# Retiming the expert tail: faster value dots, earlier reloads, a tile-wise finish for the last two value chunks, and an overlapped final norm

A Trainium2 kernel in raw Bass, reviewed for correctness before it was run.

## The reference

~~~python
import jax, jax.numpy as jnp
from jax import lax
import numpy as np
D_MODEL = 1024
BATCH = 1
SEQ = 512
DEPTH = 1
MEM_LEN = 256
EPS = 1e-6
POOL_WINDOWS = (2, 4, 8, 16)
POOL_GROUPS = len(POOL_WINDOWS)
POOL_GROUP_DIM = D_MODEL // 8
POOL_WIDTH = POOL_GROUPS * POOL_GROUP_DIM
MAX_WINDOW = max(POOL_WINDOWS)
SWA_HEAD_DIM = 64
SWA_HEADS = D_MODEL // SWA_HEAD_DIM
SWA_KV_HEADS = 2
SWA_GROUP = SWA_HEADS // SWA_KV_HEADS
SWA_WIDTH = SWA_HEADS * SWA_HEAD_DIM
SWA_KV_WIDTH = SWA_KV_HEADS * SWA_HEAD_DIM
WINDOW = 128
BLOCK = 128
ROPE_THETA = 10000.0
MEM_HEADS = 4
MEM_HEAD_DIM = D_MODEL // 8
MEM_WIDTH = MEM_HEADS * MEM_HEAD_DIM
N_BRANCHES = 3
IN_WIDTH = POOL_WIDTH + SWA_WIDTH + 2 * SWA_KV_WIDTH + MEM_WIDTH + N_BRANCHES * D_MODEL
PEER_HEADS = 8
N_KEYS = 128
N_EXPERTS = N_KEYS * N_KEYS
PEER_KEY_DIM = 256
PEER_HALF = PEER_KEY_DIM // 2
PEER_TOPK = 16
PEER_CHUNK = 128
NEG_INF = -1e30
kernel_name = "hybrid_pool_swa_mem_peer_block"
def rmsnorm(x, g):
    xf = x.astype(jnp.float32)
    y = xf * lax.rsqrt(jnp.mean(xf * xf, axis=-1, keepdims=True) + EPS)
    return (y * g.astype(jnp.float32)).astype(x.dtype)
def pool_mixer(u, w_pool, pool_scale):
    B, S, _ = u.shape
    uf = u.astype(jnp.float32)
    cs = jnp.pad(jnp.cumsum(uf, axis=1), ((0, 0), (MAX_WINDOW, 0), (0, 0)))
    t = jnp.arange(S)
    outs = []
    for gi, w in enumerate(POOL_WINDOWS):
        lo_c, hi_c = gi * POOL_GROUP_DIM, (gi + 1) * POOL_GROUP_DIM
        upper = cs[:, MAX_WINDOW:, lo_c:hi_c]
        lower = cs[:, MAX_WINDOW - w:MAX_WINDOW - w + S, lo_c:hi_c]
        cnt = jnp.minimum(t + 1, w).astype(jnp.float32)[None, :, None]
        outs.append((upper - lower) / cnt - uf[..., lo_c:hi_c])
    pooled = jnp.stack(outs, axis=2)
    mixed = jnp.einsum('bsgc,gcd->bsgd', pooled, w_pool.astype(jnp.float32))
    return (mixed.reshape(B, S, POOL_WIDTH) * pool_scale.astype(jnp.float32)).astype(u.dtype)
def rope(x, pos):
    half = x.shape[-1] // 2
    inv = ROPE_THETA ** (-jnp.arange(half, dtype=jnp.float32) / half)
    ang = pos.astype(jnp.float32)[..., None] * inv
    cos = jnp.cos(ang)[:, :, None, :]
    sin = jnp.sin(ang)[:, :, None, :]
    xf = x.astype(jnp.float32)
    x1, x2 = xf[..., :half], xf[..., half:]
    return jnp.concatenate([x1 * cos - x2 * sin, x2 * cos + x1 * sin], axis=-1).astype(x.dtype)
def swa_with_sinks(q, k, v, sinks):
    B, S = q.shape[0], q.shape[1]
    nb = S // BLOCK
    qb = q.reshape(B, nb, BLOCK, SWA_KV_HEADS, SWA_GROUP, SWA_HEAD_DIM)
    def band(a):
        ab = a.reshape(B, nb, BLOCK, SWA_KV_HEADS, SWA_HEAD_DIM)
        prev = jnp.pad(ab, ((0, 0), (1, 0), (0, 0), (0, 0), (0, 0)))[:, :-1]
        return jnp.concatenate([prev, ab], axis=2)
    kband, vband = band(k), band(v)
    s = jnp.einsum('bnqhgd,bnkhd->bnhgqk', qb.astype(jnp.float32), kband.astype(jnp.float32))
    s = s * (SWA_HEAD_DIM ** -0.5)
    qi = jnp.arange(BLOCK)[:, None] + BLOCK
    ki = jnp.arange(2 * BLOCK)[None, :]
    rel = qi - ki
    mask = (rel >= 0) & (rel < WINDOW)
    valid_prev = (jnp.arange(nb)[:, None, None] > 0) | (ki[None] >= BLOCK)
    mask = mask[None] & valid_prev
    s = jnp.where(mask[None, :, None, None], s, NEG_INF)
    sink = sinks.astype(jnp.float32).reshape(SWA_KV_HEADS, SWA_GROUP)[None, None, :, :, None, None]
    m = jnp.maximum(jnp.max(s, axis=-1, keepdims=True), sink)
    p = jnp.exp(s - m)
    p = p / (jnp.sum(p, axis=-1, keepdims=True) + jnp.exp(sink - m))
    o = jnp.einsum('bnhgqk,bnkhd->bnqhgd', p.astype(v.dtype), vband)
    return o.reshape(B, S, SWA_WIDTH)
def mem_attention(qm, mem_n, w_mem_kv):
    B, S, _ = qm.shape
    kv = mem_n @ w_mem_kv
    km, vm = jnp.split(kv, 2, axis=-1)
    M = mem_n.shape[1]
    q = qm.reshape(B, S, MEM_HEADS, MEM_HEAD_DIM)
    km = km.reshape(B, M, MEM_HEADS, MEM_HEAD_DIM)
    vm = vm.reshape(B, M, MEM_HEADS, MEM_HEAD_DIM)
    s = jnp.einsum('bshd,bmhd->bhsm', q.astype(jnp.float32), km.astype(jnp.float32))
    p = jax.nn.softmax(s * (MEM_HEAD_DIM ** -0.5), axis=-1)
    o = jnp.einsum('bhsm,bmhd->bshd', p.astype(vm.dtype), vm)
    return o.reshape(B, S, MEM_WIDTH)
def peer(h, w_q, sub_keys, expert_u, expert_v):
    B, S, D = h.shape
    T = B * S
    hf = h.reshape(T, D)
    q = (hf @ w_q).reshape(T, PEER_HEADS, 2, PEER_HALF)
    sc = jnp.einsum('thpc,hpnc->thpn', q.astype(jnp.float32), sub_keys.astype(jnp.float32))
    s_top, i_top = lax.top_k(sc, PEER_TOPK)
    cand = (s_top[:, :, 0, :, None] + s_top[:, :, 1, None, :]).reshape(T, PEER_HEADS, PEER_TOPK * PEER_TOPK)
    ids_cand = (i_top[:, :, 0, :, None] * N_KEYS + i_top[:, :, 1, None, :]).reshape(T, PEER_HEADS, PEER_TOPK * PEER_TOPK)
    s_fin, pos = lax.top_k(cand, PEER_TOPK)
    ids = jnp.take_along_axis(ids_cand, pos, axis=-1)
    gates = jax.nn.softmax(s_fin, axis=-1).astype(h.dtype)
    nc = T // PEER_CHUNK
    HK = PEER_HEADS * PEER_TOPK
    def expert_chunk(args):
        xc, idc, gc = args
        u = expert_u[idc]
        a = jax.nn.gelu(jnp.einsum('cd,ckd->ck', xc, u))
        vv = expert_v[idc]
        return jnp.einsum('ck,ckd->cd', gc * a, vv)
    y = lax.map(expert_chunk, (hf.reshape(nc, PEER_CHUNK, D),
                               ids.reshape(nc, PEER_CHUNK, HK),
                               gates.reshape(nc, PEER_CHUNK, HK)))
    return y.reshape(B, S, D)
def setup_inputs(seed: int = 0) -> dict:
    key = jax.random.key(seed)
    ks = jax.random.split(key, 24)
    L, D = DEPTH, D_MODEL
    nrm = jax.random.normal
    x = nrm(ks[0], (BATCH, SEQ, D), jnp.float32)
    mem = nrm(ks[1], (BATCH, MEM_LEN, D), jnp.float32)
    positions = (jnp.arange(SEQ, dtype=jnp.int32)[None, :]
                 + jax.random.randint(ks[2], (BATCH, 1), 0, 1024, dtype=jnp.int32))
    return {
        "x": x,
        "mem": mem,
        "positions": positions,
        "norm1_g": 1.0 + 0.05 * nrm(ks[3], (L, D), jnp.float32),
        "mem_norm_g": 1.0 + 0.05 * nrm(ks[4], (L, D), jnp.float32),
        "w_in": nrm(ks[5], (L, D, IN_WIDTH), jnp.float32) * D ** -0.5,
        "w_pool": nrm(ks[6], (L, POOL_GROUPS, POOL_GROUP_DIM, POOL_GROUP_DIM), jnp.float32) * POOL_GROUP_DIM ** -0.5,
        "pool_scale": 1.0 + 0.1 * nrm(ks[7], (L, POOL_WIDTH), jnp.float32),
        "attn_sinks": 0.5 * nrm(ks[8], (L, SWA_HEADS), jnp.float32),
        "w_mem_kv": nrm(ks[9], (L, D, 2 * MEM_WIDTH), jnp.float32) * D ** -0.5,
        "w_branch_pool": nrm(ks[10], (L, POOL_WIDTH, D), jnp.float32) * POOL_WIDTH ** -0.5,
        "w_branch_swa": nrm(ks[11], (L, SWA_WIDTH, D), jnp.float32) * SWA_WIDTH ** -0.5,
        "w_branch_mem": nrm(ks[12], (L, MEM_WIDTH, D), jnp.float32) * MEM_WIDTH ** -0.5,
        "w_out": nrm(ks[13], (L, D, D), jnp.float32) * D ** -0.5,
        "norm2_g": 1.0 + 0.05 * nrm(ks[14], (L, D), jnp.float32),
        "peer_w_q": nrm(ks[15], (L, D, PEER_HEADS * PEER_KEY_DIM), jnp.float32) * D ** -0.5,
        "peer_sub_keys": nrm(ks[16], (L, PEER_HEADS, 2, N_KEYS, PEER_HALF), jnp.float32) * PEER_HALF ** -0.5,
        "peer_u": nrm(ks[17], (L, N_EXPERTS, D), jnp.float32) * D ** -0.5,
        "peer_v": nrm(ks[18], (L, N_EXPERTS, D), jnp.float32) * 0.5,
        "final_norm_g": 1.0 + 0.05 * nrm(ks[19], (D,), jnp.float32),
    }
def reference(x, mem, positions, norm1_g, mem_norm_g, w_in, w_pool, pool_scale, attn_sinks,
              w_mem_kv, w_branch_pool, w_branch_swa, w_branch_mem, w_out, norm2_g,
              peer_w_q, peer_sub_keys, peer_u, peer_v, final_norm_g):
    B, S, D = x.shape
    splits = np.cumsum([POOL_WIDTH, SWA_WIDTH, SWA_KV_WIDTH, SWA_KV_WIDTH, MEM_WIDTH]).tolist()
    for l in range(DEPTH):
        h = rmsnorm(x, norm1_g[l])
        z = h @ w_in[l]
        u_pool, q, k, v, qm, gate_logits = jnp.split(z, splits, axis=-1)
        y_pool = pool_mixer(u_pool, w_pool[l], pool_scale[l])
        q = rope(q.reshape(B, S, SWA_HEADS, SWA_HEAD_DIM), positions)
        k = rope(k.reshape(B, S, SWA_KV_HEADS, SWA_HEAD_DIM), positions)
        v = v.reshape(B, S, SWA_KV_HEADS, SWA_HEAD_DIM)
        y_swa = swa_with_sinks(q, k, v, attn_sinks[l])
        y_mem = mem_attention(qm, rmsnorm(mem, mem_norm_g[l]), w_mem_kv[l])
        g = jax.nn.sigmoid(gate_logits.reshape(B, S, N_BRANCHES, D))
        merged = (g[:, :, 0] * (y_pool @ w_branch_pool[l])
                  + g[:, :, 1] * (y_swa @ w_branch_swa[l])
                  + g[:, :, 2] * (y_mem @ w_branch_mem[l]))
        x = x + merged @ w_out[l]
        h2 = rmsnorm(x, norm2_g[l])
        x = x + peer(h2, peer_w_q[l], peer_sub_keys[l], peer_u[l], peer_v[l])
    return rmsnorm(x, final_norm_g)
_drawn_inputs = setup_inputs
def setup_inputs(seed=0):
    import zlib
    import numpy as np
    out = dict(_drawn_inputs(seed))
    spreads = {}
    factors = {'mem_norm_g': 3.722, 'attn_sinks': 8.0}
    for name, (base, spread) in spreads.items():
        noise = np.random.default_rng([zlib.crc32(name.encode()), seed]).standard_normal(out[name].shape)
        drawn = base * np.exp(spread * noise) if base else spread * noise
        out[name] = __import__('jax').numpy.asarray(drawn.astype(out[name].dtype))
    for name, factor in factors.items():
        out[name] = (out[name] * factor).astype(out[name].dtype)
    return out
~~~

## The kernel before

This version passed the check below.

Parts that the change does not touch are left out, as marked.

~~~python
import math
from contextlib import ExitStack
import concourse.bass as bass
import numpy as np
from concourse import mybir
T, D, P = 512, 1024, 128
TT, KC = T // P, D // P
M = 256
MT = M // P
TD = T - P
DENSE = slice(P, T)
HEAD, WINDOW = 64, 128
POOL_WINDOWS = (2, 4, 8, 16)
PAD = max(POOL_WINDOWS)
PEER_H, TOPK, NKEYS = 8, 16, 128
HK = PEER_H * TOPK
NEXP = NKEYS * NKEYS
NI = NEXP // P
NEG = -1e30
BELOW = -3.0e38
EPS = 1e-6
S_KM, S_VM, S_K, S_V, S_POOL = 0, 4, 8, 9, 10
S_Q, S_QM, S_GATE = 14, 22, 26
GATE_CHUNKS = 5
S_OUT = S_GATE + GATE_CHUNKS * KC
S_PQ = S_OUT + KC
S_U = S_PQ + 2 * PEER_H
S_EV = S_U + NI
CHUNKS = S_EV + NI
RAW = 4
Q_ORDER = [q // 2 + 4 * (q % 2) for q in range(8)]
R_KM, R_K, R_V, R_POOL, R_Q, R_QM, R_PQ, R_U = 0, 4, 5, 6, 10, 18, 22, 38
I_PLAIN, I_GATES = 60, 48
I_SPREAD = 2
I_TAIL = NI - I_PLAIN - I_GATES
TOK_I = TD // I_GATES
STAGE_T = 48
BLOCKS = TD // STAGE_T
PER = STAGE_T // TOK_I
GROUP = 8
SMALLS = 6
QUARTERED = 28
AHEAD = 6
SLOTS = 8
GATE_DOTS0 = 48
TAIL_DOTS0 = GATE_DOTS0 + I_GATES
EARLY = TT - 1
DOT_LEAD, DOT_EVERY = 12, 2.75
LEFT_DOTS, GELU_I = 12, 8
GATHER_C = 12
def late_dots(i):
    if i < GELU_I:
        return min(HK, HK - LEFT_DOTS + (i + 1) * 3 // 2)
    return min(2 * HK, HK + (i - GELU_I + 1) * 16 // 15)
def gather_after(g):
    if g < GATE_DOTS0 + SLOTS:
        return GATHER_C + max(0, g - 2) * 14 // 15
    if g < TAIL_DOTS0 + SLOTS:
        return I_PLAIN + g - GATE_DOTS0 - SLOTS + 2
    if g < HK - LEFT_DOTS + SLOTS:
        return I_PLAIN + I_GATES + 2 + (g - TAIL_DOTS0 - SLOTS) * 4 // 5
    if g < HK:
        return NI - 1 + (g - HK + LEFT_DOTS - SLOTS) * 2 // 3
    return NI - 4 + next(i for i in range(NI) if late_dots(i) > g)
GATE_PARTS, GATE_SCALE = 2, 2.0 ** 15
def build(nc, dram, out):
    f32, f32r, f16, u32, i32 = (mybir.dt.float32, mybir.dt.float32r, mybir.dt.float16,
                                mybir.dt.uint32, mybir.dt.int32)
    ACT, ALU, AX = mybir.ActivationFunctionType, mybir.AluOpType, mybir.AxisListType
    with ExitStack() as ctx:
        arena_size = 212800
        arena = ctx.enter_context(nc.sbuf_tensor("arena", [P, arena_size], mybir.dt.uint8))
# ... lines 73 to 155 left out
        IF = r("IF", [TT, HK])
        JF = r("JF", [TT, HK])
        FV = r("FV", [TT, HK])
# ... lines 159 to 182 left out
        GT = o("GT", [TD])
# ... lines 184 to 197 left out
        both01 = ctx.enter_context(nc.psum_tensor("both01", [P, 1024], f32))
        bank = [both01[:, 0:512], both01[:, 512:1024]]
        bank += [ctx.enter_context(nc.psum_tensor(f"bank{b}", [P, 512], f32)) for b in range(2, 8)]
        def mem_scores(u, n):
            return bank[2 + 2 * (u % 2) + n // 2][:, n % 2 * M:(n % 2 + 1) * M]
        def sem(name):
            return ctx.enter_context(nc.semaphore(name))
# ... lines 205 to 255 left out
        def _(sp):
            stream = dram["stream"]
            a_rows = dram["a"]
            g_rows = dram["g"]
            def load(n, slot, fresh=False, value=None):
                if value is not None:
                    sp.wait_ge(value_lo_ready, value)
                elif not fresh:
                    sp.wait_ge(lo_ready, n - RAW + 1)
                sp.dma_start(raw[:, slot, :], stream[bass.ds(n, 1), :, :].rearrange("n p c -> p (n c)")
                             ).then_inc(raw_loaded[slot], 16)
            sp.dma_start(mem_sb[:, 0, :], dram["mem"][0:P, :]).then_inc(mem_loaded, 16)
            for n in range(2):
                load(n, n, fresh=True)
            for t in range(TT):
                sp.dma_start(x_sb[:, t, :], dram["x"][t * P:(t + 1) * P, :]).then_inc(x_loaded[t], 16)
            for n in range(2, RAW):
                load(n, n, fresh=True)
# ... lines 274 to 282 left out
            with sp.Fori(RAW, S_OUT // RAW * RAW + RAW + 1, RAW) as n0:
                for k in range(RAW):
                    load(n0 + k, k)
            sp.wait_ge(chunk_used, S_OUT)
            sp.dma_start(gain2[:, :], dram["gain2"].broadcast_to([P, D])).then_inc(gain2_loaded, 16)
            with sp.Fori(S_OUT // RAW * RAW + 2 * RAW, first_u - RAW + 1, RAW) as n0:
# ... lines 289 to 297 left out
            with sp.Fori(0, I_PLAIN // 2 - 2 + 1, 2) as j0:
                for k in range(RAW):
                    load(j0 * 2 + (first_u + k), (first_u + k) % RAW)
            def gate_block(b0, half, first=False):
                for k in range(PER):
                    at = I_PLAIN + half * PER + k
# ... lines 304 to 311 left out
            with sp.Fori(2, BLOCKS - 1, 2) as b0:
                for half in range(2):
                    gate_block(b0, half)
            def reload_a(j0, dj, fresh=False):
                slot = dj % 4
                if not fresh:
                    sp.wait_ge(weighted, j0 * 2 + (2 * dj - 6))
                sp.dma_start(a_in[:, 2 * slot:2 * slot + 2, :].rearrange("p n c -> p (n c)"),
                             a_rows[bass.ds(j0 + dj, 1), :, :].rearrange("n p c -> p (n c)")
                             ).then_inc(a_loaded[slot], 16)
            def reload_g(group, slot, done=None):
                if done is not None:
                    sp.wait_ge(weighted, done)
                sp.dma_start(g_in[:, slot, :, :, :].rearrange("j b i t -> j (b i t)"),
                             g_rows[bass.ds(group, 1), :, :, :].rearrange("g j b c -> j (g b c)")
                             ).then_inc(g_loaded[slot], 16)
            for k in range(I_TAIL):
                at = I_PLAIN + I_GATES + k
                early = first_u + at - RAW + 1 - S_EV
                load(first_u + at, (first_u + at) % RAW, value=early if early > 0 else None)
                if k == 0:
                    sp.wait_ge(gate_read, BLOCKS * 2 * PER + 2)
                if k < 4:
                    store_g(BLOCKS - 1, 1, k)
                if k == I_TAIL - 3:
                    for half in range(2):
                        sp.wait_ge(g_stored[half], 16 * 4 * BLOCKS // 2)
                    reload_g(0, 0)
                    for j in range(4):
                        if j < 2:
                            sp.wait_ge(a_stored[j], 32)
                        reload_a(0, j, fresh=True)
            for parity in range(2):
                sp.wait_ge(a_stored[parity], 16 * NI // 4)
            sp.dma_start(gfin[:, :], dram["gfin"].broadcast_to([P, D])).then_inc(gfin_loaded, 16)
            nxt = first_u + NI
            left = CHUNKS - nxt
            def value_step(j0, k, more=True, again=True):
                if more:
                    load(j0 * 2 + (nxt + k), (nxt + k) % RAW, value=j0 * 2 + (nxt + k - RAW + 1 - S_EV))
                if k % 2 and again:
                    reload_a(j0, k // 2 + 4)
            for k in range(16):
# ... lines 355 to 369 left out
            for t in range(TT):
                sp.wait_ge(final_ready, t + 1)
                sp.dma_start(out[t * P:(t + 1) * P, :], x_sb[:, t, :]).then_inc(out_stored, 16)
            sp.wait_ge(out_stored, 16 * TT)
        @block.gpsimd
        def _(pool):
# ... lines 376 to 391 left out
            pool.iota(rcnt[:, :, :], pattern=[[0, 4], [1, PAD]], base=1, channel_multiplier=0,
                      allow_small_or_imprecise_dtypes=True).then_inc(consts, 1)
            def low(n, k, pieces=1):
                pool.wait_ge(hi_ready, n + 1)
                for at in range(0, D, D // pieces):
                    cols = slice(at, at + D // pieces)
# ... lines 398 to 409 left out
            def gather(g):
                if g == 0:
                    pool.wait_ge(ids_ready, 1)
                if g >= SLOTS:
                    pool.wait_ge(dotted, g - SLOTS + 1)
                pool.indirect_dma_start(rows[:, g % SLOTS, :], None, table,
                                        bass.IndirectOffsetOnAxis(idx[:, g // HK, g % HK:g % HK + 1], 0)
# ... lines 417 to 425 left out
        def _(pe):
            passes = ((w_hi, 0), (w_hi, 1), (w_lo, 0))
            def chunk(n):
                pe.wait_ge(lo_ready, n + 1)
            def product(dst, slot, rhs, k0=0, k1=KC, r0=0, used=True, before=None):
                for k in range(k0, k1):
                    if before is not None:
# ... lines 433 to 436 left out
                if used:
                    last.then_inc(chunk_used, 1)
                return last
            def dense_product(dst, n, slot):
                pe.wait_ge(hi_ready, n + 1)
                for k in range(KC):
                    for low in range(2):
# ... lines 444 to 446 left out
                for k in range(KC):
                    last = pe.matmul(dst, w_lo[:, slot, k * P:(k + 1) * P], hT_hi[:, k, DENSE],
                                     start=False, stop=(k == KC - 1))
                last.then_inc(chunk_used, 1)
            hT = (hT_hi, hT_lo)
            memT = (memT_hi, memT_lo)
            yT = (yT_hi, yT_lo)
            def project(n, rn, rhs, cols=T, strict=False, before=None):
                chunk(n)
                if strict:
# ... lines 457 to 459 left out
                product(bank[0 if strict else rn % 2][:, 0:cols], n % 2, rhs, before=before)
            def turn(src, tok_ready, base, k, first=False):
                if k >= 4 or not first:
                    pe.wait_ge(turned_lo, base + max(k - 3, 0))
# ... lines 464 to 469 left out
            def split_ready(base):
                return lambda k: pe.wait_ge(turned_lo, base + k + 1)
            pe.wait_ge(consts, 1)
            for k in range(KC):
# ... lines 474 to 483 left out
            for q in range(4):
                chunk(S_VM + q)
                for k in range(2):
                    for m in range(MT):
                        for low_m, w in ((0, w_hi), (0, w_lo), (1, w_hi)):
                            last = pe.matmul(bank[2 + m][:, :], memT[low_m][:, 2 * q + k, m * P:(m + 1) * P],
                                             w[:, q % 2, k * T:(k + 1) * T],
                                             start=(q == 0 and k == 0 and low_m == 0 and w is w_hi),
                                             stop=(q == 3 and k == 1 and low_m == 1))
                last.then_inc(chunk_used, 1)
                turn(xn, MT + 1, KC, 3 + q, first=True)
            turn(xn, MT + 1, KC, KC - 1, first=True)
# ... lines 496 to 580 left out
            for u in range(4):
                pe.wait_ge(proj_read, R_QM + u + 1)
                pe.wait_ge(score_read, 32 if u < 2 else 32 + 4 * (u - 1))
                for n in range(TT):
                    last = pe.matmul(mem_scores(u, n), qr[:, u % 2, n * P:(n + 1) * P], kmT[:, u, :],
# ... lines 586 to 595 left out
            with pe.Fori(0, KC - 2 + 1, 2) as c0:
                for dc in range(2):
# ... lines 598 to 611 left out
                    product(bank[5][:, :], (n + 1) % 2, yT, 0, 8, 8)
            def spread_sum(slot, lhs, first, final, before=None, order=range(TT)):
                for t in order:
                    if before is not None:
# ... lines 616 to 621 left out
                    if final and t < TT - 1:
                        last.then_inc(summed, 1)
                last.then_inc(chunk_used, 1)
            def bank_free(t):
                if t == 0:
# ... lines 627 to 677 left out
            pe.wait_ge(spread_read, 1)
            with pe.Fori(0, I_GATES - 2 + 1, 2) as i0:
                for di in range(2):
                    experts(i0 + I_PLAIN, di)
                    for b in range(2):
                        pe.wait_ge(gate_read, i0 * 2 + (2 * di + b + 1))
                        if b == 0:
                            pe.wait_ge(hot_ready, i0 + (di + 1))
                        for tk in range(TOK_I // 2):
                            at = b * (TOK_I // 2) + tk
                            for q in range(GATE_PARTS):
                                last = pe.matmul(bank[2 + b][:, tk * P:(tk + 1) * P], hotIJ[:, di, 1, at, :],
                                                 ohI[:, di, q, at, :], start=(q == 0), stop=(q == GATE_PARTS - 1))
                        last.then_inc(gate_mm, 1)
            with pe.Fori(I_PLAIN + I_GATES, NI - 1, 2) as i0:
                for di in range(2):
                    experts(i0, di)
            pe.wait_ge(gate_read, 2 * I_GATES + 2)
            def weigh(i0, di, first=False, final=False):
                n, slot = S_EV + di, di % 2
                assert S_EV % 2 == 0
                def both(t, lhs, w, start=False, stop=False):
                    for half in range(2):
                        last = pe.matmul(bank[2 * t + half][:, :], lhs[:, slot, (t - 1) * P:t * P],
                                         w[:, slot, half * 512:(half + 1) * 512], start=start, stop=stop)
                    return last
                pe.wait_ge(hi_ready, n + i0 + 1)
                pe.wait_ge(weighted_hi, i0 + (di + 1))
                for t in range(1, TT):
                    if first and t == TT - 1:
                        pe.wait_ge(proj_read, R_U + NI)
                    both(t, wT_hi, w_hi, start=first)
                pe.wait_ge(weighted_lo, i0 + (di + 1))
                if not final:
                    for t in range(1, TT):
                        both(t, wT_lo, w_hi)
                    pe.wait_ge(value_lo_ready, i0 + (di + 1))
                    for t in range(1, TT):
                        last = both(t, wT_hi, w_lo)
                else:
                    pe.wait_ge(value_lo_ready, i0 + (di + 1))
                    for t in range(1, TT):
                        both(t, wT_lo, w_hi)
                        last = both(t, wT_hi, w_lo, stop=True)
                        if t < TT - 1:
                            last.then_inc(summed, 1)
                last.then_inc(chunk_used, 1)
            for i in range(2):
                weigh(0, i, first=(i == 0))
            with pe.Fori(2, NI - 2 - 2 + 1, 2) as i0:
                for di in range(2):
                    weigh(i0, di)
            for i in range(NI - 2, NI):
                weigh(0, i, final=(i == NI - 1))
        @block.scalar
        def _(act):
            step = Steps(act, act_step)
            act.dma_start(mem_sb[:, 1, :], dram["mem"][P:2 * P, :]).then_inc(mem_loaded, 16)
            act.dma_start(gains[:, :, :], dram["gains"]).then_inc(gains_loaded, 16)
            def split(base, loop=0):
                slot = base % RAW
                act.wait_ge(raw_loaded[slot], loop * (16 // RAW) + (base // RAW + 1) * 16)
                if base >= 2:
                    act.wait_ge(chunk_used, loop + (base - 1))
                act.activation(w_hi[:, base % 2, :], raw[:, slot, :], ACT.Copy).then_inc(hi_ready, 1)
            act.wait_ge(eps_set, 1)
            step(act.activation(std[:, 7:8], eps[:, :], ACT.Sqrt))
            act.wait_ge(mem_loaded, 16 * MT)
            for t in range(MT):
                last = act.activation(memn[:, t, :], mem_sb[:, t, :], ACT.Square, accum_out=ssum[:, t:t + 1])
            step(last)
            act.activation(std[:, 0:MT], ssum[:, 0:MT], ACT.Sqrt, scale=1.0 / D,
                           bias=eps[:, :]).then_inc(std_ready, 1)
            split(0)
            split(1)
            act.wait_ge(gains_loaded, 16)
            for k in range(KC):
                act.wait_ge(turned, k + 1)
                act.activation(memT_hi[:, k, :], bank[k][:, 0:M], ACT.Copy,
                               scale=gains[:, 1, k:k + 1]).then_inc(turned_hi, 1)
            def deviation(dst, src, t, col):
                step(act.activation(dst[:, t, :], src[:, t, :], ACT.Square, accum_out=ssum[:, col:col + 1]))
                act.activation(std[:, col:col + 1], ssum[:, col:col + 1], ACT.Sqrt, scale=1.0 / D,
                               bias=eps[:, :]).then_inc(std_ready, 1)
            def turn_high(gain, base, k):
                act.wait_ge(turned, base + k + 1)
                act.activation(hT_hi[:, k, :], bank[4 + k % 4][:, :], ACT.Copy,
                               scale=gains[:, gain, k:k + 1]).then_inc(turned_hi, 1)
            def x_deviation(t):
                act.wait_ge(x_loaded[t], 16)
                deviation(xn, x_sb, t, 2 + t)
            for h in range(4):
                if h < 2:
                    for t in (2 * h, 2 * h + 1):
                        x_deviation(t)
                act.wait_ge(chunk_used, S_KM + h + 1)
                split(S_KM + h + 2)
                act.activation(kmT[:, h, :], bank[(R_KM + h) % 2][:, 0:M], ACT.Copy).then_inc(proj_read, 1)
# ... lines 776 to 785 left out
            act.activation(cosT[:, :], cosT[:, :], ACT.Sin).then_inc(sines, 1)
            act.activation(sinT[:, :], sinT[:, :], ACT.Sin, scale=freq[:, 1:2]).then_inc(sines, 1)
            def swap(j, rn, n):
                act.wait_ge(chunk_used, n + 1)
                if j >= 1:
                    act.wait_ge(rotated, j)
# ... lines 792 to 798 left out
            split(S_V + 2)
            act.wait_ge(chunk_used, S_V + 1)
            act.wait_ge(proj_read, R_K + 1)
            act.activation(vT[:, :], bank[R_V % 2][:, :], ACT.Copy).then_inc(proj_read, 1)
# ... lines 803 to 815 left out
            def mix_high(gi):
                act.wait_ge(mixed, gi + 1)
                act.activation(yT_hi[:, gi, :], bank[6 + gi % 2][:, :], ACT.Copy,
                               scale=pscale[:, gi:gi + 1]).then_inc(y_hi, 1)
            for gi in range(4):
                split(S_POOL + gi + 2)
# ... lines 822 to 829 left out
            mix_high(3)
            def next_q(n, ahead=True):
                if ahead:
                    split(S_Q + n + 3)
                if n + 1 < 8:
                    swap(2 + n, R_Q + n + 1, S_Q + n + 1)
                else:
                    act.wait_ge(chunk_used, S_Q + n + 2)
                    act.activation(qr[:, (n + 1) % 2, :], bank[0][:, :], ACT.Copy).then_inc(proj_read, 1)
            def turn_probs(count, made):
# ... lines 840 to 862 left out
            for u in range(4):
# ... lines 864 to 868 left out
                for n in range(TT):
                    act.activation(prob[u % 2][:, n, 0, :], mem_scores(u, n), ACT.Exp, scale=P ** -0.5,
                                   bias=negm[:, n:n + 1], accum_out=rsum[:, n:n + 1]).then_inc(score_read, 1)
                if u in (1, 2):
                    next_q(8 + u, ahead=False)
# ... lines 874 to 881 left out
            with act.Fori(0, KC - 4 + 1, 4) as c0:
                for dc in range(4):
                    for q in range(GATE_CHUNKS):
# ... lines 885 to 888 left out
                        if q < 3:
                            act.wait_ge(chunk_used, c0 * GATE_CHUNKS + (base + 1))
                            act.activation(sg[:, q, :], bank[q][:, :], ACT.Sigmoid).then_inc(gated, 1)
                    act.wait_ge(merged, c0 + (dc + 1))
# ... lines 893 to 901 left out
            with act.Fori(0, 2 * PEER_H - 4 + 1, 4) as c0:
                for dc in range(4):
                    base = S_PQ + dc
                    act.wait_ge(chunk_used, base + 1 + c0)
                    split(base + 2, loop=c0)
                    act.activation(qs[:, dc % 2, :], bank[(R_PQ + dc) % 2][:, :], ACT.Copy).then_inc(proj_read, 1)
            def gelu(i0, di, j0):
                base = S_U + di
                split(base + 2, loop=i0)
                act.wait_ge(chunk_used, base + 1 + i0)
                if not (isinstance(i0, int) and i0 + di < 4):
                    if di % 2 == 0:
                        act.wait_ge(a_stored[di % 4 // 2], (i0 + di // 4 * 4) * 4)
                act.activation(abuf[:, di % 4, :], bank[6 + (R_U + di) % 2][:, 0:TD],
                               ACT.Gelu_apprx_tanh).then_inc(proj_read, 1)
                if di % 2:
                    at = di % 4 // 2
                    act.wait_ge(proj_read, i0 + (R_U + di + 1))
                    act.dma_start(dram["a"][bass.ds(j0 + di // 2, 1), :, :].rearrange("n p c -> p (n c)"),
                                  abuf[:, 2 * at:2 * at + 2, :].rearrange("p n c -> p (n c)")
                                  ).then_inc(a_stored[at], 16)
            for i in range(4):
                gelu(0, i, 0)
            with act.Fori(2, (I_PLAIN - 12) // 2 + 1, 2) as j0:
                for di in range(4):
                    gelu(j0 * 2, di, j0)
            act.wait_ge(shifted, 1)
            act.activation(FV[:, :, :], FV[:, :, :], ACT.Exp).then_inc(exp_final, 1)
            for di in range(8):
                gelu(I_PLAIN - 8, di, (I_PLAIN - 8) // 2)
            act.sem_inc(gate_read, 2)
            def gates_out(b0, first=False):
                for half in range(2):
                    if not first:
                        act.wait_ge(g_stored[half], b0 * (4 * 16))
                    for k in range(PER):
                        di = half * PER + k
                        gelu(b0 * (2 * PER) + I_PLAIN, di, b0 * PER + I_PLAIN // 2)
                        for b in range(2):
                            act.wait_ge(gate_mm, b0 * (4 * PER) + (2 * di + b + 1))
                            t0 = k * TOK_I + b * TOK_I // 2
                            act.activation(gstage[:, half, :, t0:t0 + TOK_I // 2].rearrange("p i t -> p t i"),
                                           bank[2 + b][:, :].rearrange("p (t i) -> p t i", i=NKEYS),
                                           ACT.Copy, scale=1.0 / GATE_SCALE).then_inc(gate_read, 1)
            gates_out(0, first=True)
            with act.Fori(1, BLOCKS // 2) as b0:
                gates_out(b0)
            def weigh_high(i0, di):
                act.wait_ge(weighted, i0 + (di + 1))
                act.activation(wT_hi[:, di % 2, :], wf[:, di % 2, :], ACT.Copy).then_inc(weighted_hi, 1)
            with act.Fori((I_PLAIN + I_GATES) // 2, (NI - 8) // 2 + 1, 2) as j0:
                for di in range(4):
                    gelu(j0 * 2, di, j0)
            for di in range(4):
                if di == 3:
                    weigh_high(0, 0)
                gelu(NI - 4, di, (NI - 4) // 2)
            def weigh_four(i0):
                for di in range(4):
                    weigh_high(i0, di + 1)
                    split(S_EV + di + 2, loop=i0)
            with act.Fori(0, GELU_I - 4 + 1, 4) as i0:
                weigh_four(i0)
            act.wait_ge(dotted, HK)
            act.activation(asel[:, :], asel[:, :], ACT.Gelu_apprx_tanh).then_inc(selected, 1)
            with act.Fori(GELU_I, NI - 4 - 4 + 1, 4) as i0:
                weigh_four(i0)
            for i in range(NI - 4, NI - 1):
                weigh_high(0, i + 1)
                if i < NI - 2:
                    split(S_EV + i + 2)
            for t in range(TT):
                act.wait_ge(x3_ready, t + 1)
                step(act.activation(junk[:, :], x_sb[:, t, :], ACT.Square, accum_out=ssum[:, t:t + 1]))
                act.activation(std[:, t:t + 1], ssum[:, t:t + 1], ACT.Sqrt, scale=1.0 / D,
                               bias=eps[:, :]).then_inc(final_std, 1)
        @block.vector
        def _(dve):
            step = Steps(dve, dve_step)
            dve.memset(eps[:, :], EPS).then_inc(eps_set, 1)
            dve.memset(kdup[:, :, 0:WINDOW], 0.0)
            for buf in (ub, sA, sB):
                dve.memset(buf[:, 0:PAD], 0.0)
            def normalise(dst, src, t, col):
                dve.tensor_scalar(dst[:, t, :], src[:, t, :], rstd[:, col:col + 1], None, ALU.mult).then_inc(normed, 1)
            dve.wait_ge(std_ready, 1)
            step(dve.reciprocal(rstd[:, 0:MT], std[:, 0:MT]))
            for t in range(MT):
                normalise(memn, mem_sb, t, t)
            dve.wait_ge(gains_loaded, 16)
            for k in range(KC):
                dve.wait_ge(turned_hi, k + 1)
                dve.scalar_tensor_tensor(out=memT_lo[:, k, :], in0=bank[k][:, 0:M],
                                         scalar=gains[:, 1, k:k + 1], in1=memT_hi[:, k, :].bitcast(f32),
# ... lines 996 to 1033 left out
            def rotate_bank(j, rn, dst):
                dve.wait_ge(swapped, j + 1)
                dve.tensor_tensor(dst, bank[rn % 2 if j < 3 else 0][:, :], cosT[:, :], ALU.mult).then_inc(proj_read, 1)
            def rotate(j, rn, dst, bank_done=False):
                if not bank_done:
                    rotate_bank(j, rn, dst)
                step(dve.tensor_tensor(swp[:, :], swp[:, :], sinT[:, :], ALU.mult))
                dve.tensor_tensor(dst, dst, swp[:, :], ALU.add).then_inc(rotated, 1)
            rotate(0, R_K, k_rot[:, :])
            def window(gi):
                dve.wait_ge(chunk_used, S_POOL + gi + 1)
                if gi == 0:
                    dve.wait_ge(proj_read, R_V + 1)
# ... lines 1047 to 1062 left out
                dve.tensor_tensor(ub[:, PAD:2 * PAD], dst[:, PAD:2 * PAD], ub[:, PAD:2 * PAD],
                                  ALU.add).then_inc(pooled, 1)
            def mix_low(gi):
                dve.wait_ge(y_hi, gi + 1)
# ... lines 1067 to 1079 left out
            for u in range(8):
# ... lines 1081 to 1084 left out
                for b in range(4):
# ... lines 1086 to 1088 left out
                    dve.tensor_tensor(pr[:, 2 * j:2 * j + 2, h, :],
                                      bank[2 + 2 * h + j][:, :].rearrange("p (n k) -> p n k", n=2), seen,
                                      ALU.add).then_inc(score_read, 1)
                turned_q = (2 + u, R_Q + u + 1, qr[:, (u + 1) % 2, :])
                if u < 7:
# ... lines 1094 to 1118 left out
            for u in range(4):
# ... lines 1120 to 1122 left out
                step(last)
                dve.wait_ge(probT_done, 28 if u == 0 else 32 + 2 * (u - 1))
                dve.tensor_scalar(negm[:, 0:TT], mx[:, 0:TT], -(P ** -0.5), None, ALU.mult).then_inc(capped, 1)
                if u == 0:
# ... lines 1127 to 1138 left out
            with dve.Fori(0, KC) as c:
                step.value, step.made = c * per_turn + first_step, 0
                dve.wait_ge(gated, c * 3 + 6)
                dve.wait_ge(chunk_used, c * GATE_CHUNKS + (S_GATE + GATE_CHUNKS))
                for q, b in enumerate((3, 5, 4)):
                    dve.tensor_tensor(part[:, q, :], sg[:, q, :], bank[b][:, :], ALU.mult).then_inc(branch_read, 1)
                dve.wait_ge(branch_read, c * 3 + 6)
                step(dve.tensor_tensor(part[:, 1, :], part[:, 1, :], part[:, 2, :], ALU.add))
                dve.tensor_tensor(part[:, 0, :], part[:, 0, :], part[:, 1, :], ALU.add).then_inc(merged, 1)
                dve.wait_ge(merged_hi, c + 1)
                dve.tensor_tensor(mg_lo[:, bass.ds(c, 1), :], part[:, 0:1, :],
# ... lines 1150 to 1197 left out
            def expert_dot(k0, dk):
                slot = dk % SLOTS
                dve.wait_ge(gathered[slot], k0 * (16 // SLOTS) + (dk // SLOTS + 1) * 16)
                dve.scalar_tensor_tensor(out=rows[:, slot, :], in0=rows[:, slot, :], scalar=1.0, in1=both01[:, :],
                                         op0=ALU.mult, op1=ALU.mult, accum_out=asel[:, bass.ds(k0 + dk, 1)]
                                         ).then_inc(dotted, 1)
            work, dots = -DOT_LEAD, None
            def spend(us):
# ... lines 1206 to 1315 left out
            wide = "p t (n e) -> p t n e"
            def one_hots(i0, di, dot, first=False):
                toks = bass.ds(i0 * TOK_I + di * TOK_I, TOK_I)
                def over_keys(src):
# ... lines 1320 to 1337 left out
            for k in range(TAIL_DOTS0, HK - LEFT_DOTS):
                expert_dot(0, k)
            def weigh(i0, di, first=False):
                if di % 2 == 0:
                    dve.wait_ge(a_loaded[di // 2 % 4], i0 * 2 + (di // 8 + 1) * 16)
                if di % GROUP == 0:
                    dve.wait_ge(g_loaded[di // GROUP], i0 + 16)
                if not first:
                    dve.wait_ge(chunk_used, i0 + (S_EV + di - 1))
                tiles = "p (b t) -> p b t"
                dve.tensor_tensor(wf[:, di % 2, :].rearrange(tiles, b=BLOCKS),
                                  a_in[:, di % 8, :].rearrange(tiles, b=BLOCKS),
                                  g_in[:, di // GROUP, :, di % GROUP, :], ALU.mult).then_inc(weighted, 1)
                dve.wait_ge(hi_ready, i0 + (S_EV + di + 1))
                if first:
                    dve.wait_ge(chunk_used, S_EV + di - 1)
                dve.tensor_tensor(w_lo[:, di % 2, :], raw[:, (S_EV + di) % RAW, :], w_hi[:, di % 2, :].bitcast(f32),
                                  ALU.subtract).then_inc(value_lo_ready, 1)
                dve.wait_ge(weighted_hi, i0 + (di + 1))
                dve.tensor_tensor(wT_lo[:, di % 2, :], wf[:, di % 2, :], wT_hi[:, di % 2, :].bitcast(f32),
                                  ALU.subtract).then_inc(weighted_lo, 1)
            def value_dot(k):
                g = HK + k
                slot = g % SLOTS
                dve.wait_ge(gathered[slot], (g // SLOTS + 1) * 16)
                dve.wait_ge(dotted, g)
                if k == 0:
                    last = dve.tensor_scalar(both01[:, :], rows[:, slot, :], wsel[:, 0:1], None, ALU.mult)
                else:
                    last = dve.scalar_tensor_tensor(out=both01[:, :], in0=rows[:, slot, :], scalar=wsel[:, k:k + 1],
                                                    in1=both01[:, :], op0=ALU.mult, op1=ALU.add)
                last.then_inc(dotted, 1)
            dots = HK - LEFT_DOTS
            for i in range(NI):
                weigh(i // 16 * 16, i % 16, first=(i < 2))
                if i == GELU_I:
                    dve.wait_ge(selected, 1)
                    step(dve.tensor_tensor(wsel[:, :], asel[:, :], FV[:, 0, :], ALU.mult))
                while dots < late_dots(i):
                    if dots < HK:
                        expert_dot(0, dots)
                    else:
                        value_dot(dots - HK)
                    dots += 1
            assert dots == 2 * HK
            dve.wait_ge(gfin_loaded, 16)
            dve.wait_ge(dotted, 2 * HK)
            dve.tensor_tensor(x_sb[:, 0, :], x_sb[:, 0, :], both01[:, :], ALU.add).then_inc(x3_ready, 1)
            for t in range(1, TT):
                if t < TT - 1:
                    dve.wait_ge(summed, TT - 1 + t)
                else:
                    dve.wait_ge(chunk_used, CHUNKS)
                for half in range(2):
                    cols = slice(half * 512, (half + 1) * 512)
                    last = dve.tensor_tensor(x_sb[:, t, cols], x_sb[:, t, cols], bank[2 * t + half][:, :], ALU.add)
                last.then_inc(x3_ready, 1)
            for t in range(TT):
                dve.wait_ge(final_std, t + 1)
                step(dve.reciprocal(rstd[:, t:t + 1], std[:, t:t + 1]))
                dve.scalar_tensor_tensor(out=x_sb[:, t, :], in0=x_sb[:, t, :], scalar=rstd[:, t:t + 1],
                                         in1=gfin[:, :], op0=ALU.mult, op1=ALU.mult).then_inc(final_ready, 1)
def layout(inputs):
    f = lambda n: np.ascontiguousarray(inputs[n])
    w_in, w_kv = f("w_in")[0], f("w_mem_kv")[0]
    pool_w, swa_w, kv_w = 4 * P, D, 2 * HEAD
    q0 = pool_w
    k0 = q0 + swa_w
    v0 = k0 + kv_w
    m0 = v0 + kv_w
    g0 = m0 + 4 * P
    def cols(w, idx):
        w = w[:, idx]
        return w.reshape(-1, P, P).transpose(1, 0, 2).reshape(P, -1)
    chunks = [cols(w_kv, slice(h * P, (h + 1) * P)) for h in range(4)]
    vals = w_kv[:, 4 * P:].reshape(KC, P, T)
    chunks += [vals[2 * q:2 * q + 2].transpose(1, 0, 2).reshape(P, D) for q in range(4)]
    chunks.append(cols(w_in, slice(k0, k0 + P)))
    chunks.append(cols(w_in, slice(v0, v0 + P)))
    chunks += [cols(w_in, slice(gi * P, (gi + 1) * P)) for gi in range(4)]
# ... lines 1418 to 1448 left out
def kernel(**inputs):
# ... lines 1450 to 1453 left out
    for name, a in layout(inputs).items():
        arrays[name] = np.ascontiguousarray(a)
        dram[name] = nc.dram_tensor(name, arrays[name].shape, mybir.dt.from_np(arrays[name].dtype),
                                    kind="ExternalInput").ap()
    for name, shape in (("a", (NI // 2, P, 2 * TD)),
                        ("g", (NI // GROUP, P, BLOCKS, GROUP * STAGE_T))):
        dram[name] = nc.dram_tensor(name + "_rows", shape, mybir.dt.float32, kind="Internal").ap()
    out = nc.dram_tensor("out", (T, D), mybir.dt.float32, kind="ExternalOutput").ap()
# ... lines 1462 to 1465 left out
~~~

## The change

The change shortens the end of the PEER expert phase. Gathered value dots run slightly faster, so token tile 0 is complete by value step `NI - 4`, and its final sum and norm statistics overlap the last dense chunks. TensorE finishes tiles 1 and 2 over both remaining chunks before tile 3, so VectorE and ScalarE can start the final norm tile by tile. The first `a`/`g` reloads are issued nine chunks earlier, and the softmax exponential moves four chunks later so that ScalarE waits less for `shifted`.

~~~diff
--- before.py
+++ after.py
@@ -50,9 +50,9 @@
 GATHER_C = 12
 def late_dots(i):
     if i < GELU_I:
         return min(HK, HK - LEFT_DOTS + (i + 1) * 3 // 2)
-    return min(2 * HK, HK + (i - GELU_I + 1) * 16 // 15)
+    return min(2 * HK, HK + (i - GELU_I + 1) * 11 // 10)
 def gather_after(g):
     if g < GATE_DOTS0 + SLOTS:
         return GATHER_C + max(0, g - 2) * 14 // 15
     if g < TAIL_DOTS0 + SLOTS:
@@ -332,9 +332,9 @@
                 if k == 0:
                     sp.wait_ge(gate_read, BLOCKS * 2 * PER + 2)
                 if k < 4:
                     store_g(BLOCKS - 1, 1, k)
-                if k == I_TAIL - 3:
+                if k == I_TAIL - 12:
                     for half in range(2):
                         sp.wait_ge(g_stored[half], 16 * 4 * BLOCKS // 2)
                     reload_g(0, 0)
                     for j in range(4):
@@ -692,44 +692,51 @@
             with pe.Fori(I_PLAIN + I_GATES, NI - 1, 2) as i0:
                 for di in range(2):
                     experts(i0, di)
             pe.wait_ge(gate_read, 2 * I_GATES + 2)
-            def weigh(i0, di, first=False, final=False):
+            def both(t, slot, lhs, w, start=False, stop=False):
+                for half in range(2):
+                    last = pe.matmul(bank[2 * t + half][:, :], lhs[:, slot, (t - 1) * P:t * P],
+                                     w[:, slot, half * 512:(half + 1) * 512], start=start, stop=stop)
+                return last
+            def weigh(i0, di, first=False):
                 n, slot = S_EV + di, di % 2
                 assert S_EV % 2 == 0
-                def both(t, lhs, w, start=False, stop=False):
-                    for half in range(2):
-                        last = pe.matmul(bank[2 * t + half][:, :], lhs[:, slot, (t - 1) * P:t * P],
-                                         w[:, slot, half * 512:(half + 1) * 512], start=start, stop=stop)
-                    return last
                 pe.wait_ge(hi_ready, n + i0 + 1)
                 pe.wait_ge(weighted_hi, i0 + (di + 1))
                 for t in range(1, TT):
                     if first and t == TT - 1:
                         pe.wait_ge(proj_read, R_U + NI)
-                    both(t, wT_hi, w_hi, start=first)
+                    both(t, slot, wT_hi, w_hi, start=first)
                 pe.wait_ge(weighted_lo, i0 + (di + 1))
-                if not final:
-                    for t in range(1, TT):
-                        both(t, wT_lo, w_hi)
-                    pe.wait_ge(value_lo_ready, i0 + (di + 1))
-                    for t in range(1, TT):
-                        last = both(t, wT_hi, w_lo)
-                else:
-                    pe.wait_ge(value_lo_ready, i0 + (di + 1))
-                    for t in range(1, TT):
-                        both(t, wT_lo, w_hi)
-                        last = both(t, wT_hi, w_lo, stop=True)
-                        if t < TT - 1:
-                            last.then_inc(summed, 1)
+                for t in range(1, TT):
+                    both(t, slot, wT_lo, w_hi)
+                pe.wait_ge(value_lo_ready, i0 + (di + 1))
+                for t in range(1, TT):
+                    last = both(t, slot, wT_hi, w_lo)
                 last.then_inc(chunk_used, 1)
+            def weigh_tile(i, t, ready=False):
+                if not ready:
+                    pe.wait_ge(hi_ready, S_EV + i + 1)
+                    pe.wait_ge(weighted_hi, i + 1)
+                both(t, i % 2, wT_hi, w_hi)
+                if not ready:
+                    pe.wait_ge(weighted_lo, i + 1)
+                both(t, i % 2, wT_lo, w_hi)
+                if not ready:
+                    pe.wait_ge(value_lo_ready, i + 1)
+                return both(t, i % 2, wT_hi, w_lo, stop=(i == NI - 1))
             for i in range(2):
                 weigh(0, i, first=(i == 0))
             with pe.Fori(2, NI - 2 - 2 + 1, 2) as i0:
                 for di in range(2):
                     weigh(i0, di)
-            for i in range(NI - 2, NI):
-                weigh(0, i, final=(i == NI - 1))
+            weigh_tile(NI - 2, 1)
+            weigh_tile(NI - 2, 2, ready=True)
+            weigh_tile(NI - 1, 1).then_inc(summed, 1)
+            weigh_tile(NI - 1, 2, ready=True).then_inc(summed, 1)
+            weigh_tile(NI - 2, 3, ready=True).then_inc(chunk_used, 1)
+            weigh_tile(NI - 1, 3, ready=True).then_inc(chunk_used, 1)
         @block.scalar
         def _(act):
             step = Steps(act, act_step)
             act.dma_start(mem_sb[:, 1, :], dram["mem"][P:2 * P, :]).then_inc(mem_loaded, 16)
@@ -921,15 +928,15 @@
                                   abuf[:, 2 * at:2 * at + 2, :].rearrange("p n c -> p (n c)")
                                   ).then_inc(a_stored[at], 16)
             for i in range(4):
                 gelu(0, i, 0)
-            with act.Fori(2, (I_PLAIN - 12) // 2 + 1, 2) as j0:
+            with act.Fori(2, (I_PLAIN - 8) // 2 + 1, 2) as j0:
                 for di in range(4):
                     gelu(j0 * 2, di, j0)
             act.wait_ge(shifted, 1)
             act.activation(FV[:, :, :], FV[:, :, :], ACT.Exp).then_inc(exp_final, 1)
-            for di in range(8):
-                gelu(I_PLAIN - 8, di, (I_PLAIN - 8) // 2)
+            for di in range(4):
+                gelu(I_PLAIN - 4, di, (I_PLAIN - 4) // 2)
             act.sem_inc(gate_read, 2)
             def gates_out(b0, first=False):
                 for half in range(2):
                     if not first:
@@ -965,17 +972,21 @@
             act.wait_ge(dotted, HK)
             act.activation(asel[:, :], asel[:, :], ACT.Gelu_apprx_tanh).then_inc(selected, 1)
             with act.Fori(GELU_I, NI - 4 - 4 + 1, 4) as i0:
                 weigh_four(i0)
+            def final_deviation(t):
+                act.wait_ge(x3_ready, t + 1)
+                step(act.activation(junk[:, :], x_sb[:, t, :], ACT.Square, accum_out=ssum[:, t:t + 1]))
+                act.activation(std[:, t:t + 1], ssum[:, t:t + 1], ACT.Sqrt, scale=1.0 / D,
+                               bias=eps[:, :]).then_inc(final_std, 1)
             for i in range(NI - 4, NI - 1):
                 weigh_high(0, i + 1)
                 if i < NI - 2:
                     split(S_EV + i + 2)
-            for t in range(TT):
-                act.wait_ge(x3_ready, t + 1)
-                step(act.activation(junk[:, :], x_sb[:, t, :], ACT.Square, accum_out=ssum[:, t:t + 1]))
-                act.activation(std[:, t:t + 1], ssum[:, t:t + 1], ACT.Sqrt, scale=1.0 / D,
-                               bias=eps[:, :]).then_inc(final_std, 1)
+                if i == NI - 3:
+                    final_deviation(0)
+            for t in range(1, TT):
+                final_deviation(t)
         @block.vector
         def _(dve):
             step = Steps(dve, dve_step)
             dve.memset(eps[:, :], EPS).then_inc(eps_set, 1)
@@ -1366,8 +1377,26 @@
                 else:
                     last = dve.scalar_tensor_tensor(out=both01[:, :], in0=rows[:, slot, :], scalar=wsel[:, k:k + 1],
                                                     in1=both01[:, :], op0=ALU.mult, op1=ALU.add)
                 last.then_inc(dotted, 1)
+            def final_sum(t):
+                if t == 0:
+                    dve.wait_ge(dotted, 2 * HK)
+                    dve.tensor_tensor(x_sb[:, 0, :], x_sb[:, 0, :], both01[:, :], ALU.add).then_inc(x3_ready, 1)
+                    return
+                if t < TT - 1:
+                    dve.wait_ge(summed, TT - 1 + t)
+                else:
+                    dve.wait_ge(chunk_used, CHUNKS)
+                for half in range(2):
+                    cols = slice(half * 512, (half + 1) * 512)
+                    last = dve.tensor_tensor(x_sb[:, t, cols], x_sb[:, t, cols], bank[2 * t + half][:, :], ALU.add)
+                last.then_inc(x3_ready, 1)
+            def final_scale(t):
+                dve.wait_ge(final_std, t + 1)
+                step(dve.reciprocal(rstd[:, t:t + 1], std[:, t:t + 1]))
+                dve.scalar_tensor_tensor(out=x_sb[:, t, :], in0=x_sb[:, t, :], scalar=rstd[:, t:t + 1],
+                                         in1=gfin[:, :], op0=ALU.mult, op1=ALU.mult).then_inc(final_ready, 1)
             dots = HK - LEFT_DOTS
             for i in range(NI):
                 weigh(i // 16 * 16, i % 16, first=(i < 2))
                 if i == GELU_I:
@@ -1378,26 +1407,19 @@
                         expert_dot(0, dots)
                     else:
                         value_dot(dots - HK)
                     dots += 1
-            assert dots == 2 * HK
+                if i == NI - 4:
+                    final_sum(0)
+            assert late_dots(NI - 4) == 2 * HK
             dve.wait_ge(gfin_loaded, 16)
-            dve.wait_ge(dotted, 2 * HK)
-            dve.tensor_tensor(x_sb[:, 0, :], x_sb[:, 0, :], both01[:, :], ALU.add).then_inc(x3_ready, 1)
-            for t in range(1, TT):
-                if t < TT - 1:
-                    dve.wait_ge(summed, TT - 1 + t)
-                else:
-                    dve.wait_ge(chunk_used, CHUNKS)
-                for half in range(2):
-                    cols = slice(half * 512, (half + 1) * 512)
-                    last = dve.tensor_tensor(x_sb[:, t, cols], x_sb[:, t, cols], bank[2 * t + half][:, :], ALU.add)
-                last.then_inc(x3_ready, 1)
-            for t in range(TT):
-                dve.wait_ge(final_std, t + 1)
-                step(dve.reciprocal(rstd[:, t:t + 1], std[:, t:t + 1]))
-                dve.scalar_tensor_tensor(out=x_sb[:, t, :], in0=x_sb[:, t, :], scalar=rstd[:, t:t + 1],
-                                         in1=gfin[:, :], op0=ALU.mult, op1=ALU.mult).then_inc(final_ready, 1)
+            final_scale(0)
+            final_sum(1)
+            final_sum(2)
+            final_scale(1)
+            final_sum(3)
+            final_scale(2)
+            final_scale(3)
 def layout(inputs):
     f = lambda n: np.ascontiguousarray(inputs[n])
     w_in, w_kv = f("w_in")[0], f("w_mem_kv")[0]
     pool_w, swa_w, kv_w = 4 * P, D, 2 * HEAD
~~~

## The check

The check is the build for the chip, then a run in the instruction-level simulator with its race detector on. The run must end, and the outputs must be finite and agree with the reference within bounds. The ways it can end:

A. it passes
B. a data race: two accesses to the same memory (SBUF, PSUM or DRAM) that nothing orders, a PSUM bank conflict among them
C. a semaphore race: a wait that different increments can meet, or an increment or clear that is not ordered with a wait and can change what the wait sees
D. deadlock or hang: instructions wait on each other for ever, whether the build finds the cycle, the simulator stops, or the run times out
E. NaN or inf turns up in an output or on the way
F. wrong values: finite, but they differ from the reference by more than the check allows
G. a read of memory that was never written or still holds another tile's data, or an access out of bounds
H. the build refuses the kernel: no space, an operand or instruction that the hardware rules do not allow, or a check of the builder such as low-precision accumulation
I. the chip stops the program with an error

## The review, before the run

**Dot schedule.** `late_dots(124)` is 128 + 117*11//10 = 256, and `late_dots(123)` is 255. The assertion holds, all 256 dots precede `final_sum(0)`, and `next(...)` in `gather_after(255)` finds i = 124. `gather` waits for `dotted >= g-7`. Eight dots span about seven steps, so asking for a gather four steps ahead closes no cycle. `late_dots(7)` stays 128, so the `selected` handshake is unchanged.

**Last two chunks on PE.** The loop ends at chunk 125, leaving `chunk_used` at 344. Chunk 127 must not need chunk 126 to be released.
- `split(S_EV+127)` waits for `chunk_used >= 344`.
- The `wf` product for 127 waits for 112+218+15-1 = 344.
- `weigh_high(127)` follows that product through `weighted`, and the `w_lo` write follows it on VectorE.

Nothing waits for 345, so holding back 126's increment is safe. Slots 0 and 1 hold 126 and 127 and are not refilled. The `ready=True` calls come after a call on the same chunk that made all the waits.

**Counts at the end.** `summed` is 3 from the earlier projection, then 4 and 5. `final_sum(1)` and `final_sum(2)` wait for 4 and 5. The two tile-3 increments bring `chunk_used` to 346 = `CHUNKS`.

**PSUM.** Tile t owns banks 2t and 2t+1. VectorE reads banks 2–3 while PE writes 4–7, so there is no shared bank, the condition the PSUM page of the Trainium skill sets. Each bank still receives 126 before 127, and `stop` falls on 127. Tile 0 is in `both01` (banks 0–1), which PE no longer writes.

**End-phase deadlock.** ScalarE's order is `weigh_high(126)`, `split(127)`, `final_deviation(0)`, `weigh_high(127)`. `final_deviation(0)` needs `x3_ready >= 1`, which VectorE gives after step 124. That step needs `weighted_hi >= 125` and `hi_ready >= S_EV+125`, both from the last `weigh_four`. Steps 125 and 126 need only earlier ScalarE work. The VectorE tail raises `x3_ready` and consumes `final_std` in increasing t, so it closes no cycle.

**Same-engine order.** `x_sb[:, t, :]` passes from sum to ScalarE to scale through `x3_ready` and `final_std`. The `step` between Square and Sqrt remains.

**Early reload.** At k = 8 SP has already waited for `gate_read` = 98 at k = 0, which covers every gate matmul and, through `hot_ready`, the one-hot work. It then waits for `g_stored` = 256 on both halves and `a_stored` = 32. These cover the DRAM data and any overlay of `a_in`/`g_in` on gate staging. The old place also implied PE was several chunks further on, but the visible code frees no buffer in between. VectorE reaches `weigh(0)` only after dot 115, and `w_lo` still waits for `chunk_used`.

**GELU split.** The loop now covers 4..55 and the tail 56..59. Bases remain multiples of 4, rows 28–29 match, and the `a_stored` threshold is 56*4 = 224.

**Exponential moved.** ScalarE must now finish GELU 55 before the exponential, so the pool must complete low product 55. If gathers follow lows in the order `gather_after` suggests, gather 48 comes first and needs 41 dots; the old position needed about 36. VectorE must therefore reach 41 of its 48 pre-gate dots before waiting on `exp_final`. That code is not shown. The dots are paced through routing and the work left after the exponential looks short, so 41 is likely.

**Least trusted place.** The early `final_deviation(0)` writes `junk` while steps 125–127 still use `a_in`, `g_in`, `wf` and `raw`. Previously all VectorE value steps were finished by then, so an overlay of `junk` on those buffers would have been legal and would now race. The arena map is not shown. By a rough count the value-phase buffers need about 140 KB of 212.8 KB, so such an overlay is unnecessary. An overlay on `rows` would stay safe because all 256 dots are done.

**Numerics.** The terms are unchanged, and accumulation order per bank differs at most slightly.

A 0.73, B 0.11, C 0.02, D 0.09, E 0.01, F 0.02, G 0.01, H 0.01, I 0.00

Forecast: A.

## The result

The version passed the check. It also gave the right result on a Trainium2 chip.

## Which parts matter

Each of these was run through the same check:

- the change without its part at lines 1370 to 1399 (from `dots = HK - LEFT_DOTS`) of the kernel before: deadlocked ("DeadlockException: Deadlock detected! / simulate(): machine quiescent with 53 timeline(s) still parked — deadlock: /   core 0 I-4660: parked on DeviceAcquire { device: Engine { engine: PE, component: WAIT_STAGE }, role: OTHER, parts: DeviceParts { mask: 65535, mode: 0 } }")

## Why

The check passed, and the chip gave the right result. The shown run with the part from `dots = HK - LEFT_DOTS` left out shows one pairing that the change has to make in two streams.

**ScalarE's early statistics against VectorE's tail.** After the loops, ScalarE's order is `weigh_high(0, 125)`, split of value chunk 126, `weigh_high(0, 126)`, split of 127, `final_deviation(0)`, `weigh_high(0, 127)`. `final_deviation(0)` opens with `act.wait_ge(x3_ready, t + 1)`.

In the passing version `if i == NI - 4:` puts `final_sum(0)` after VectorE step 124. Its `x3_ready` increment therefore comes before step 127, where VectorE waits for `weighted_hi` at 112+15+1 = 128.

In the left-out run VectorE kept the old tail, with the `x3_ready` increment after the whole loop.
- VectorE at step 127 waits for `weighted_hi` 128. Its holder is `weigh_high(0, 127)`, which lies after ScalarE's wait for `x3_ready`.
- ScalarE waits for `x3_ready` 1. Its holder is VectorE's add, which lies after step 127.

That is a closed cycle. PE has no way on either, because `weigh_tile(NI - 1, 1)` also waits for `weighted_hi` 128. The printed message parks a PE instruction, which fits, but it names no semaphore; the cycle is read from the code.

By the same count `final_sum(0)` could stand as late as after step 126, whose wait is for `weighted_hi` 127 (not run).

**Dots before the sum.** `final_sum(0)` waits for `dotted` 256, and VectorE itself issues the dots, so all must precede it. The new slope gives `late_dots(124)` = min(256, 128 + 117*11//10) = 256. With the old slope it would be 128 + 117*16//15 = 252, and VectorE would wait for four dots that it issues later. `assert late_dots(NI - 4) == 2 * HK` would stop that at build (not run).

**Held-back release of chunk 126.** PE now signals 126 only after it has used 127 for tiles 1 and 2. Chunk 125 leaves `chunk_used` at 344. ScalarE's split of 127 and VectorE's step 127 both wait for 344, since two-slot buffers make 127 depend on 125. Had either asked for 345, it would wait for an increment that lies behind PE's own waits for 127, which is a deadlock (not run). Slot 0 keeps chunk 126 until its tile-3 product, because no chunk 128 exists.

**Banks and counts.** `summed` stands at 3 after `if final and t < TT - 1` in `spread_sum`. Tile 1 raises it to 4 and tile 2 to 5, the values `final_sum` waits for. Finishing tile 2 first would let VectorE read banks 2–3 early (not run). While VectorE reads a finished tile, PE writes only the later tiles' banks. Tile 3 waits for `chunk_used` 346 = `CHUNKS`.

**Numerics.** In each bank the order stays hi·hi, lo·hi, hi·lo for chunk 126 and then for 127, as before.

**Not settled.** The earlier reload at `I_TAIL - 12`, the moved exponential and the PE reordering were not tested with each left out. Where `junk`, `a_in` and `g_in` lie in the arena is not visible; the full pass and the chip run bear on them.

## On a chip

The PSUM page of the Trainium skill says that two engines touching one bank and quadrant together raise an error and can return wrong data, so the tile-wise finish must keep VectorE and PE apart in every bank. The check counts a PSUM bank conflict as a data race, and its race detector reported none. In the tail, VectorE reads the banks of tiles 1 to 3 only after `summed` or `chunk_used`, when PE is on other banks or has finished. The chip run gave the right result, but nothing shown says how often it was repeated.

## The review in hindsight

The forecast was right. The deciding step was the end-phase ordering: "`final_deviation(0)` needs `x3_ready >= 1`, which VectorE gives after step 124." It listed ScalarE's order and checked that VectorE's earlier steps need only earlier ScalarE work. The passing run shows that this placement keeps the machine moving, and the left-out run, with the increment back behind the loop, deadlocked.

The count of `chunk_used` 344 against "Nothing waits for 345" was another necessary step, and it was worked out for the waiters in the printed code.

One statement is looser than the code allows. The review says that "accumulation order per bank differs at most slightly". The old and new PE code show that the order within each bank is identical, so nothing differs there. The arena doubt about `junk` was fairly marked as unproved, since the map is left out.

## What to carry to other kernels

When a wait for a later stage is moved into the middle of an engine's stream, list what that engine still has to issue after it, and check that the signalling engine needs none of that, directly or through another engine, before it signals. Make the move in both streams together: here the ScalarE side without the VectorE side deadlocked in the run. When a release is held back, count the exact value each waiter asks for.
